# A change to a kernel

A Trainium2 kernel in raw Bass. Each change is traced through the code before it is run; then its result is given, and at the end why.

## The inputs

From the reference program:

~~~python
D_MODEL = 1024
BATCH = 1
SEQ = 128
DEPTH = 1
DEC_BATCH = 1
DEC_SEQ = 512
PAST_LEN = 128
GRID_W = 64
N_HEADS = 6
HEAD_DIM = 64
V_DIM = 2 * HEAD_DIM
ATTN_QK_WIDTH = N_HEADS * 2 * HEAD_DIM
ATTN_V_WIDTH = N_HEADS * V_DIM
N_FOURIER_GROUPS = 4
FOURIER_GROUP_DIM = 64
FOURIER_WIDTH = N_FOURIER_GROUPS * FOURIER_GROUP_DIM
IN_WIDTH = 2 * ATTN_QK_WIDTH + ATTN_V_WIDTH + FOURIER_WIDTH + 2 * D_MODEL
N_EXPERTS = 16
CAPACITY_FACTOR = 2
D_FF = 2816
ROPE_THETA = 10000.0
Q_BLOCK = 128
EPS = 1e-6
SUBLN_EPS = 1e-5
N_MOD = 6
kernel_name = 'hybrid_diffusion_diffattn_fnet_ec'
_drawn_inputs = setup_inputs
def setup_inputs(seed: int = 0) -> dict:
    key = jax.random.key(seed)
    ks = jax.random.split(key, 32)
    f32 = jnp.float32
    nrm = lambda k, shape, s: jax.random.normal(k, shape, f32) * s
    return {
        'x_prompt': nrm(ks[0], (BATCH, SEQ, D_MODEL), 1.0),
        'x_sample': nrm(ks[1], (DEC_BATCH, DEC_SEQ, D_MODEL), 1.0),
        'c': nrm(ks[2], (DEC_BATCH, D_MODEL), 1.0),
        'cache_k': nrm(ks[3], (DEC_BATCH, DEPTH, N_HEADS, PAST_LEN, 2 * HEAD_DIM), 1.0),
        'cache_v': nrm(ks[4], (DEC_BATCH, DEPTH, N_HEADS, PAST_LEN, V_DIM), 1.0),
        'c_ctx': nrm(ks[5], (D_MODEL,), 1.0),
        'w_mod': nrm(ks[6], (DEPTH, D_MODEL, N_MOD * D_MODEL), 0.5 * D_MODEL ** -0.5),
        'b_mod': nrm(ks[7], (DEPTH, N_MOD * D_MODEL), 0.02),
        'g_pre_mix': 1.0 + nrm(ks[8], (DEPTH, D_MODEL), 0.02),
        'g_post_mix': 1.0 + nrm(ks[9], (DEPTH, D_MODEL), 0.02),
        'g_pre_ffn': 1.0 + nrm(ks[10], (DEPTH, D_MODEL), 0.02),
        'g_post_ffn': 1.0 + nrm(ks[11], (DEPTH, D_MODEL), 0.02),
        'w_in': nrm(ks[12], (DEPTH, D_MODEL, IN_WIDTH), D_MODEL ** -0.5),
        'lam_q1': nrm(ks[13], (DEPTH, HEAD_DIM), 0.1),
        'lam_k1': nrm(ks[14], (DEPTH, HEAD_DIM), 0.1),
        'lam_q2': nrm(ks[15], (DEPTH, HEAD_DIM), 0.1),
        'lam_k2': nrm(ks[16], (DEPTH, HEAD_DIM), 0.1),
        'g_subln': 1.0 + nrm(ks[17], (DEPTH, V_DIM), 0.02),
        'w_proj_attn': nrm(ks[18], (DEPTH, ATTN_V_WIDTH, D_MODEL), ATTN_V_WIDTH ** -0.5),
        'w_proj_fourier': nrm(ks[19], (DEPTH, FOURIER_WIDTH, D_MODEL), FOURIER_WIDTH ** -0.5),
        'w_out': nrm(ks[20], (DEPTH, D_MODEL, D_MODEL), D_MODEL ** -0.5),
        'w_router': nrm(ks[21], (DEPTH, D_MODEL, N_EXPERTS), D_MODEL ** -0.5),
        'w_gate': nrm(ks[22], (DEPTH, N_EXPERTS, D_MODEL, D_FF), D_MODEL ** -0.5),
        'w_up': nrm(ks[23], (DEPTH, N_EXPERTS, D_MODEL, D_FF), D_MODEL ** -0.5),
        'w_down': nrm(ks[24], (DEPTH, N_EXPERTS, D_FF, D_MODEL), D_FF ** -0.5),
    }
def setup_inputs(seed=0):
    import zlib
    import numpy as np
    out = dict(_drawn_inputs(seed))
    spreads = {}
    factors = {'g_post_ffn': 8.0, 'lam_k1': 2.902, 'lam_k2': 2.874, 'g_subln': 3.295}
    for name, (base, spread) in spreads.items():
        noise = np.random.default_rng([zlib.crc32(name.encode()), seed]).standard_normal(out[name].shape)
        drawn = base * np.exp(spread * noise) if base else spread * noise
        out[name] = __import__('jax').numpy.asarray(drawn.astype(out[name].dtype))
    for name, factor in factors.items():
        out[name] = (out[name] * factor).astype(out[name].dtype)
    return out
~~~

## The kernel

This version passes the check below. Parts that the changes do not touch are left out, as marked.

~~~python
from contextlib import ExitStack
import math
import numpy as np
import concourse.bass as bass
from concourse import mybir
F32 = mybir.dt.float32
F32R = mybir.dt.float32r
U32 = mybir.dt.uint32
I32 = mybir.dt.int32
ALU = mybir.AluOpType
ACT = mybir.ActivationFunctionType
AXX = mybir.AxisListType.X
P = 128
D = 1024
KD = D // P
LAT = 512
CTX = 128
TOK = LAT + CTX
NT = TOK // P
NL = LAT // P
H = 6
DH = 64
QKV = H * 2 * DH
HALF = QKV // 2
FW = 256
# ... lines 26 to 35 left out
CT = CL + CC
NMOD = 6
NMB = NMOD * D // 512
# ... lines 39 to 44 left out
NITEM = H * NT
NG = H + 2
SB0 = 16512
def constants():
    tok = np.arange(LAT)
    half = DH // 4
# ... lines 51 to 67 left out
        return np.asarray(v, dtype=np.float32).reshape(-1, P).T
# ... lines 69 to 71 left out
def lam_rows(i):
    lam = np.concatenate([np.asarray(i[n])[0] for n in ("lam_q1", "lam_k1", "lam_q2", "lam_k2")])
    return np.tile(lam, (P, 1))
# ... lines 75 to 87 left out
def down_blocks(w_down):
    pairs = np.asarray(w_down)[0].reshape(E_, NF // 2, 2, P, D).transpose(0, 1, 3, 2, 4)
    return np.ascontiguousarray(pairs).reshape(E_, NF // 2, P, 2 * D)
def projection_blocks(w_in):
# ... lines 92 to 101 stand in the diff
def program(nc, a, o):
    w_mod, w_in, w_out = a["w_mod_blocks"], a["w_in_blocks"], a["w_out"][0]
    w_gu, w_gu_rest, w_dn = a["w_gu"], a["w_gu_rest"], a["w_dn"]
    y_prompt, y_sample, new_k, new_v = o
    with ExitStack() as ctx:
        def at(name, off, shape, dt=F32):
            return nc.alloc_sbuf_tensor_at(name, shape, dt, offset=SB0 + off)
        def sem(name):
            return ctx.enter_context(nc.semaphore(name))
        ps = ctx.enter_context(nc.psum_tensor("ps", [P, 8, 512], F32))
        xn_dram = nc.dram_tensor("xn_dram", [TOK, D], F32)
        ysum_dram = nc.dram_tensor("ysum_dram", [2 * TOK, 512], F32)
        RING = 135168
        E0 = RING + NT * D * 4
# ... lines 116 to 118 left out
        qT = at("qT", 0, [P, H, TOK])
        kT = at("kT", 15360, [P, H, KEYS])
        vr = at("vr", 33792, [P, 6, QKV])
# ... lines 122 to 128 stand in the diff
        Gs = at("Gs", 98304, [P, NT, 2, 256])
# ... lines 130 to 143 stand in the diff
        B0 = 110592
        ggrow = at("ggrow", 33792, [P, 2, D])
        row = [at(f"row{i}", B0 + 8192 + i * 4096, [P, D]) for i in range(2)]
        h2T = [at(f"h2T{i}", B0 + 16384 + i * 4096, [P, KD, P]) for i in range(2)]
        fin = at("fin", 0, [P, NT, D])
# ... lines 149 to 155 stand in the diff
        M0 = E0 + 32768
        mT = at("mT", M0, [P, KD, TOK])
        wo_hi, wo_lo = at("wo_hi", 0, [P, KD, D], F32R), at("wo_lo", E0, [P, KD, D], F32R)
# ... lines 159 to 202 left out
        idx_g = small("idx_g", [CT, 1], I32)
# ... lines 204 to 219 stand in the diff
        mod_done, mod1_ready, mod2_ready = sem("mod_done"), sem("mod1_ready"), sem("mod2_ready")
        h_even, h_odd = sem("h_even"), sem("h_odd")
        z_done, z_act, z_dve = sem("z_done"), sem("z_act"), sem("z_dve")
# ... lines 223 to 225 left out
        s_done, negm_ready, p_ready, a_ready = sem("s_done"), sem("negm_ready"), sem("p_ready"), sem("a_ready")
        aT_done, aT_ev, pv_done, o_taken, ss_done, ss_taken, o_rstd, rT_done, oT_ev = (
            sem(n) for n in ("aT_done", "aT_ev", "pv_done", "o_taken", "ss_done", "ss_taken", "o_rstd", "rT_done", "oT_ev"))
        gate_done, sig_done, pf_ev, pa_done, mg_ev = (
            sem(n) for n in ("gate_done", "sig_done", "pf_ev", "pa_done", "mg_ev"))
# ... lines 231 to 245 left out
            sem(n) for n in ("idxg_set", "idxs_set", "gathered", "scattered"))
# ... lines 247 to 253 stand in the diff
        p_chain = sem("p_chain")
        v_chain = sem("v_chain")
        x_mul, x_add = sem("x_mul"), sem("x_add")
        N_M1 = 4
# ... lines 258 to 270 stand in the diff
        def bank(u):
            return (6, 7, 4, 5)[u] if u < 4 else u % 4
# ... lines 273 to 277 left out
        QK = [u for u, x in enumerate(UNITS) if x[0] in "qk"]
        MOD_AT, MOD_T_AT = {}, {}
        behind, slot = 0, 0
        for kind, i in FLOW[N_M1:]:
            if kind == "in":
                behind, slot = min(u for u, x in enumerate(UNITS) if x[1] == i) + 1, 0
            else:
# ... lines 285 to 290 stand in the diff
        GROUPS = [[(h, NL, h % 3) for h in range(3 * g, 3 * g + 3)] for g in range(2)]
        GROUPS += [[(h, t, t) for t in range(NL)] for h in range(H)]
        items = [x for group in GROUPS for x in group]
        group_end = [sum(len(x) for x in GROUPS[:g + 1]) - 1 for g in range(NG)]
        def parts_of(i):
            return 1 if items[i][1] == NL else 2
# ... lines 297 to 314 stand in the diff
            return t if t == NL else NL - 1 - t
        def cond(t):
            return 1 if t == NL else 0
        def slab_multiplied(eng, kind, i):
            if kind == "in":
                eng.wait_ge(z_done, max(u for u, x in enumerate(UNITS) if x[1] == i) + 1)
            else:
                eng.wait_ge(mrow_done, i + 1)
# ... lines 323 to 347 left out
        def loaded(eng, kind, i):
            if kind == "in":
                eng.wait_ge(ld_slab[i % 2], 16 * (i // 2 + 2))
            elif i < 3:
                eng.wait_ge(ld_slab[i], 16)
            elif i == 3:
                eng.wait_ge(ld_slab_x, 16)
            elif i % 2 == 0:
                eng.wait_ge(ld_slab[2], 16 * ((i - N_M1) // 2 + 2))
            else:
                eng.wait_ge(ld_slab_y, 16 * ((i - N_M1) // 2 + 1))
        block = ctx.enter_context(nc.Block())
        @block.sync
        def _(sp):
            sp.dma_start(par[:, :], a["small"]).then_inc(ld_par, 16)
            for t in TILES:
                src = a["x_prompt"][0] if t == NL else a["x_sample"][0, t * P:(t + 1) * P]
                sp.dma_start(x1[:, home(t), :], src).then_inc(ld_x[t], 16)
            def load_slab(kind, i):
# ... lines 367 to 373 stand in the diff
                    elif i > N_M1 + 1:
                        slab_multiplied(sp, "mod", i - 2)
                    arrived = ld_slab[i] if i < 3 else ld_slab_x if i == 3 else (ld_slab[2], ld_slab_y)[i % 2]
                    sp.dma_start(dst[:, :, :].rearrange("p k n -> p (k n)"), w_mod[i]).then_inc(arrived, 16)
                else:
# ... lines 379 to 383 left out
                    sp.dma_start(dst[:, :, 0:n], w_in[:, c0:c0 + KD * n].rearrange("p (k n) -> p k n", k=KD)).then_inc(
# ... lines 385 to 387 left out
            sp.dma_start(rope[:, :, :, :].rearrange("p t c d -> p t (c d)"), a["rope"]).then_inc(ld_tab, 16)
            sp.dma_start(lamv[:, :], a["lam"]).then_inc(ld_lam, 16)
            for x in FLOW[N_M1:N_M1 + 3]:
# ... lines 391 to 417 stand in the diff
            sp.wait_ge(nv_stored, 16)
# ... lines 419 to 431 left out
                    sp.dma_start(dst[:, 0:1536], w_gu_rest[e, k]).then_inc(w_ld[n % RS], 16)
# ... lines 433 to 439 stand in the diff
                sp.dma_start(dst, fout[:, t, :]).then_inc(out_stored, 16)
# ... lines 441 to 536 left out
        def _(pe):
            def mm(out, lhsT, rhs, first, last, **kw):
                return pe.matmul(out, lhsT, rhs, start=first, stop=last, **kw)
# ... lines 540 to 603 left out
            def transposes(j):
# ... lines 605 to 610 left out
                src = zr[j % 3][:, :]
                for h in range(3):
                    last = pe.transpose(b[:, h * P:(h + 1) * P], src[:, h * P:(h + 1) * P], ident)
                last.then_inc(t_done, 1)
            for u, (kind, n, half, t) in enumerate(UNITS):
# ... lines 616 to 627 stand in the diff
                for i in MOD_T_AT.get(u, ()):
# ... lines 629 to 633 left out
            pe.wait_ge(ld_cache, 32)
            pe.wait_ge(ld_dft, 48)
            wait_unit(pe, 3)
            pe.wait_ge(mod_summed, NMB)
# ... lines 638 to 646 left out
            for c in range(2):
                for i in range(2 * NL):
                    t, part = divmod(i, 2)
# ... lines 650 to 693 left out
            def squares(g, i):
                pe.wait_ge(o_taken, g + 1)
                if 1 <= i:
                    pe.wait_ge(aT_ev, parts_before(min(i - 1, NITEM)))
# ... lines 698 to 700 left out
            def spread(g, i):
                pe.wait_ge(o_rstd, g + 1)
                pe.wait_ge(aT_ev, parts_before(min(i - 1, NITEM)))
                for x in range(len(GROUPS[g])):
# ... lines 705 to 727 stand in the diff
                    scores(i)
# ... lines 729 to 746 left out
                if 1 <= i <= NITEM and parts_of(i - 1) == 2:
                    turn(i - 1, 1)
# ... lines 749 to 767 stand in the diff
                                                GG1[:, c, k:k + 1].to_broadcast([P, P]), ident)
                    last.then_inc(gg_done, 1)
            def out_proj(i, part):
# ... lines 771 to 775 left out
                if i == 0 and part == 0:
                    pe.wait_ge(mg_ev, KD)
                for n in range(2):
                    for k in range(KD):
# ... lines 780 to 785 left out
                        hi, lo = mT_hi[:, k, t * P:(t + 1) * P], mT_lo[:, k, t * P:(t + 1) * P]
# ... lines 787 to 878 left out
            def inner(G, c, g):
                if G < 2:
                    x, half = divmod(c, 2)
# ... lines 882 to 929 left out
        def _(act):
# ... lines 931 to 937 left out
            def mod_copy(i):
# ... lines 939 to 942 left out
                act.activation(mrow[:, :], ps[:, 6 + i % 2, :], ACT.Copy).then_inc(mrow_ready, 1)
# ... lines 944 to 946 left out
            for k in range(1, KD, 2):
                act.wait_ge(xT_lat, k + 1)
                act.activation(hT[:, k, 0:LAT], ps[:, k % 4, :], ACT.Identity, bias=modT[:, SH1 + k, 0:1],
                               scale=A1[:, 0, k:k + 1]).then_inc(h_odd, 1)
            act.wait_ge(xT_ctx, 1)
            for k in range(4, KD):
# ... lines 953 to 958 stand in the diff
                act.wait_ge(t_done, j + 1)
                b = ps[:, 4 + j % 2, 0:HALF].rearrange("p (h t) -> p h t", h=3)
                kind, _, half, t = UNITS[QK[j]]
                h0 = 3 * half
                if kind == "q":
                    act.activation(qT[:, h0:h0 + 3, t * P:(t + 1) * P], b, ACT.Copy, scale=DH ** -0.5).then_inc(t_ev, 1)
                else:
                    act.activation(kT[:, h0:h0 + 3, P + t * P:2 * P + t * P], b, ACT.Copy).then_inc(t_ev, 1)
            for u, (kind, n, half, t) in enumerate(UNITS):
                if kind == "f" or kind == "v" or t == NL:
                    act.wait_ge(z_done, u + 1)
                if kind == "f":
                    c0, c1 = (0, LAT) if t < NL else (LAT, TOK)
                    act.activation(fT[:, half, c0:c1], ps[:, bank(u), 0:c1 - c0], ACT.Copy).then_inc(z_act, 1)
                elif kind == "v":
                    act.activation(vr[:, t + 1, half * HALF:(half + 1) * HALF], ps[:, bank(u), 0:HALF],
                                   ACT.Copy).then_inc(z_act, 1)
                elif t == NL:
# ... lines 977 to 979 left out
                    act.activation(zr[j % 3][:, :], ps[:, bank(u), 0:HALF], ACT.Copy).then_inc(z_act, 1)
                if u - 1 in QK:
# ... lines 982 to 987 stand in the diff
            for c in range(2):
                act.wait_ge(fm_done, c + 3)
                act.activation(fmT[:, c, LAT:TOK], ps[:, 2 + c, 0:CTX], ACT.Copy).then_inc(fm_ev, 1)
# ... lines 991 to 1001 left out
            def turned(i, part):
# ... lines 1003 to 1005 left out
                if g >= 1 and x == 0:
                    act.wait_ge(pv_done, g)
                j0, n = (0, 1) if parts_of(i) == 1 else ((0, 3), (3, 2))[part]
                act.activation(aT[:, j0:j0 + n, x * P:(x + 1) * P], ps[:, 4, 0:n * P].rearrange("p (j q) -> p j q", j=n),
                               ACT.Copy).then_inc(aT_ev, 1)
            def o_take(g):
                act.wait_ge(pv_done, g + 1)
                if g >= 1:
                    act.wait_ge(ss_done, g)
                    act.wait_ge(oT_ev, g)
# ... lines 1016 to 1054 stand in the diff
                act.activation(wo_hi[:, k, :], wo_sb[:, k, :], ACT.Copy).then_inc(wo_hi_ready, 1)
            for m in range(KD):
# ... lines 1057 to 1109 left out
            def result_out(e):
# ... lines 1111 to 1113 left out
                act.activation(yrB[0:64, :], ps[0:64, 4, :], ACT.Copy,
                               scale=gB[:, bass.ds(number(e), 1)]).then_inc(yb_low, 1)
# ... lines 1116 to 1132 left out
            act.wait_ge(gg2_done, 1)
            for b in range(4):
# ... lines 1135 to 1141 stand in the diff
            steps = [0]
            def link(ins):
# ... lines 1144 to 1146 left out
            for t in TILES:
                dve.wait_ge(x_rs, TILES.index(t) + 1)
                dve.tensor_scalar(xn[:, t, :], x1[:, home(t), :], rsx[:, t:t + 1], None, ALU.mult).then_inc(xn_ready, 1)
# ... lines 1150 to 1175 left out
            last.then_inc(h_even, 1)
            dve.wait_ge(ld_par, 16)
            dve.tensor_scalar(gsub[:, :], pT[:, 96:97], 1.0 - LAM_INIT, None, ALU.mult)
            dve.wait_ge(ld_lam, 16)
            for i in range(2):
                dve.tensor_tensor_reduce(zt[:, DH * i:DH * (i + 1)], lamv[:, 2 * i * DH:(2 * i + 1) * DH],
                                         lamv[:, (2 * i + 1) * DH:(2 * i + 2) * DH], 1.0, 0.0,
# ... lines 1183 to 1188 stand in the diff
                dve.wait_ge(z_done, u + 1)
                if j >= 3:
# ... lines 1191 to 1207 left out
                dve.tensor_tensor(z[:, :], z[:, :], zt[:, :], ALU.add).then_inc(z_dve, 1)
            for u, (kind, n, half, t) in enumerate(UNITS):
                if u in QK and t < NL:
# ... lines 1211 to 1216 stand in the diff
            for c in range(2):
                dve.scalar_tensor_tensor(GG1[:, c, :], modT[:, GT1:GT1 + KD, c], 0.5, pT[:, G_POST_MIX:G_POST_MIX + KD],
# ... lines 1219 to 1222 left out
            for t in range(NT):
                for c in range(2):
# ... lines 1225 to 1230 stand in the diff
                for c in range(2):
                    n = 2 * i + c
# ... lines 1233 to 1244 left out
            def mean_square(g):
                n = len(GROUPS[g])
                dve.wait_ge(ss_done, g + 1)
                dve.tensor_scalar(o_rs[:, g, 0:n], ps[:, 4, 0:n], 1.0 / (2 * DH), SUB_EPS, ALU.mult,
                                  ALU.add).then_inc(ss_taken, 1)
            def normed(g):
# ... lines 1251 to 1253 left out
                if t == NL:
                    out = oT[:, h:h + n, LAT:TOK]
                    dve.scalar_tensor_tensor(out, o_sb[:, 0:n * P].rearrange("p (j q) -> p j q", j=n), gsub[:, 0:1],
                                             ps[:, 4, 0:n * P].rearrange("p (j q) -> p j q", j=n), ALU.mult,
                                             ALU.mult).then_inc(oT_ev, 1)
# ... lines 1259 to 1273 stand in the diff
                if i - 3 in group_end:
# ... lines 1275 to 1288 stand in the diff
            def out_low(k):
# ... lines 1290 to 1299 stand in the diff
                link(dve.scalar_tensor_tensor(t_pa[:, LAT:TOK], gate[:, LAT:TOK], 1.0, ps[:, 2 + m % 2, 0:P], ALU.add,
                                              ALU.mult))
                dve.tensor_tensor(mT[:, m, :], mT[:, m, :], t_pa[:, :], ALU.add).then_inc(mg_ev, 1)
# ... lines 1303 to 1396 left out
            def tokens_scaled(e):
                dve.wait_ge(xeT_done, val(e, 1, 1))
                for c, (c0, c1) in enumerate(((0, CL), (CL, CT))):
                    src = ps[:, 6:8, 0:4 * CT].rearrange("p b (k c) -> p b k c", k=4)[:, :, :, c0:c1]
# ... lines 1401 to 1415 left out
            def turned_second(e, G):
# ... lines 1417 to 1420 left out
                for half in range(2):
                    p0 = 64 * half
                    src = ps[p0:p0 + 64, 6, 0:3 * P].rearrange("p (g y h t) -> p g y h t", g=3, y=2, h=2)[:, :, :, half, :]
# ... lines 1424 to 1455 left out
            for t in range(NT):
# ... lines 1457 to 1459 left out
                dve.tensor_tensor(fout[:, t, :], fout[:, t, :], x1[:, home(t), :], ALU.add).then_inc(f_ready, 1)
_INS = ["x_prompt", "x_sample", "c", "cache_k", "cache_v", "c_ctx", "w_mod", "b_mod", "g_pre_mix", "g_post_mix",
# ... lines 1462 to 1464 left out
def kernel(**inputs):
    import concourse.bacc as _bacc
# ... lines 1467 to 1475 stand in the diff
    given["ck"] = cached_keys(inputs["cache_k"])
    given["cv"] = cached_values(inputs["cache_v"])
# ... lines 1478 to 1481 left out
    given = {n: np.ascontiguousarray(v, dtype=np.float32) for n, v in given.items()}
# ... lines 1483 to 1489 left out
~~~

## The check

Each version is built for the chip and then run in the instruction-level simulator with its race detector on. The run must end, and the outputs must be finite and agree with the reference within bounds. A version can fail by a data race, a semaphore race, a deadlock, NaN or inf, wrong values, a read of memory that it has not written, or a refusal by the build. The simulator fills memory that was never written with NaN and refuses most reads of bytes that still belong to an earlier tile. The race detector takes semaphore waits and drains, with what follows from them, as order. Queue order serves between TensorE's matmuls and transposes, except in the row-tile case below; on another engine it does not order a compute instruction's write after an earlier compute instruction's read, whatever the distance. It also counts as data races, when nothing orders them, two engines on one PSUM bank and 32-partition quadrant, reads included; two matmuls from different row tiles of one tiling mode into one bank and quadrant; and two Pool instructions in which different Q7 cores both read or both write the same 16 partitions, the cores being counted from each operand's start partition. A wait on an engine's compute instruction covers its earlier compute instructions. Most reads of SBUF or PSUM bytes last written under another tensor's name are refused, padding included.

## Change 1, to the kernel above

~~~diff
--- before.py
+++ after.py
@@ -92,10 +92,12 @@
     w = np.asarray(w_in)[0].reshape(KD, P, -1)
     cols = [(3 * QKV, FW)] + [(i * HALF, HALF) for i in (2, 3, 0, 1, 4, 5)]
     return np.concatenate([w[:, :, c:c + n].transpose(1, 0, 2).reshape(P, KD * n) for c, n in cols], 1)
-def gate_blocks(w_in, w_fourier):
-    w = np.asarray(w_in)[0][:, 3 * QKV + FW:].reshape(KD, P, 2, KD, P).transpose(3, 1, 2, 0, 4).reshape(KD, P, 2 * KD * P)
-    f = np.asarray(w_fourier)[0].reshape(2, P, KD, P).transpose(2, 1, 0, 3).reshape(KD, P, 2 * P)
-    return np.concatenate([w, f], 2)
+def gate_blocks(w_in):
+    return np.asarray(w_in)[0][:, 3 * QKV + FW:].reshape(KD, P, 2, KD, P).transpose(3, 2, 1, 0, 4).reshape(KD, 2, P, KD * P)
+def fourier_blocks(w_fourier):
+    return np.asarray(w_fourier)[0].reshape(2, P, KD, P).transpose(2, 1, 0, 3).reshape(KD, P, 2 * P)
+def attention_blocks(w_attn):
+    return np.asarray(w_attn)[0].reshape(H, P, KD, P).transpose(2, 1, 0, 3).reshape(KD, P, H * P)
 def modulation_blocks(w_mod):
     blocks = np.asarray(w_mod)[0].reshape(KD, P, NMB, 512).transpose(2, 1, 0, 3)
     return np.ascontiguousarray(blocks).reshape(NMB, P, KD * 512)
@@ -122,7 +124,8 @@
         xn = at("xn", 52224, [P, NT, D])
         oT = at("oT", 52224, [P, H, TOK])
         fmT = at("fmT", 67584, [P, 2, TOK])
-        hT = at("hT", 72704, [P, KD, TOK])
+        hT, hT_lo = at("hT", 72704, [P, KD, TOK]), at("hT_lo", 72704, [P, KD, TOK], F32R)
+        hT_hi = at("hT_hi", RING, [P, KD, TOK], F32R)
         mrow1 = [at(f"mrow1_{i}", 46080 + i * 2048, [P, 512]) for i in range(2)]
         mrow2 = [at(f"mrow2_{i}", 52224 + i * 2048, [P, 512]) for i in range(2)]
         fT = at("fT", 93184, [P, 2, TOK])
@@ -130,14 +133,17 @@
         dftl = at("dftl", 108544, [P, NL, 2, LAT])
         dftc = at("dftc", 124928, [P, 2, CTX])
         chan = at("chan", 125952, [P, 256])
-        w_pa = at("w_pa", 93184, [P, H, D])
+        w_pa = [at(f"w_pa{m}", 15360 + m * 3072 if m < H else 41984 + (m - H) * 3072, [P, H, P]) for m in range(KD)]
         rope = at("rope", 126976, [P, NL, 2, DH])
         zr = [at(f"zr{i}", 129024 + i * 1536, [P, HALF]) for i in range(3)]
         zt = at("zt", 133632, [P, HALF])
-        gw = [at(f"gw{i}", E0 + i * 9216, [P, 18, P]) for i in range(2)]
-        aT = at("aT", E0 + 18432, [P, 5, LAT])
-        t_f = at("t_f", E0 + 28672, [P, TOK])
-        t_a = at("t_a", RING, [P, KD, TOK])
+        aT = at("aT", E0, [P, 5, LAT])
+        w_pf = [at(f"w_pf{i}", E0 + 10240 + i * 1024, [P, 2, P]) for i in range(2)]
+        gq = [at(f"gq{i}", E0 + 12288 + i * 4096, [P, KD, P]) for i in range(3)]
+        gq_lo = [at(f"gq_lo{i}", E0 + 12288 + i * 4096, [P, KD, P], F32R) for i in range(3)]
+        gq_hi = [at(f"gq_hi{i}", o_, [P, KD, P], F32R) for i, o_ in enumerate((E0 + 24576, E0 + 28672, E0 + 48128, 0))]
+        t_f = at("t_f", 113664, [P, TOK])
+        t_a = at("t_a", 93184, [P, KD, TOK])
         o_sb, o_sq = at("o_sb", 117760, [P, LAT]), at("o_sq", 119808, [P, LAT])
         t_pa = at("t_pa", 117760, [P, TOK])
         o_rs = at("o_rs", 124416, [P, NG, 4])
@@ -149,7 +155,11 @@
         fout = at("fout", 20480, [P, NT, D])
         ggrow2 = at("ggrow2", 40960, [P, 2, D])
         slab = [at(f"slab{i}", E0 + i * 16384, [P, KD, 512]) for i in range(3)]
-        slab_x, slab_y = at("slab_x", 0, [P, KD, 512]), at("slab_y", 56320, [P, KD, 512])
+        slab_x = at("slab_x", 0, [P, KD, 512])
+        slab_y = [at(f"slab_y{i}", o_, [P, KD, 512]) for i, o_ in enumerate((33792, 56320))]
+        in_slab = [at(f"in_slab{i}", E0 + i * 12288, [P, KD, HALF]) for i in range(2)]
+        in_lo = [at(f"in_lo{i}", E0 + i * 12288, [P, KD, HALF], F32R) for i in range(2)]
+        in_hi = [at(f"in_hi{i}", E0 + 24576 + i * 12288, [P, KD, HALF], F32R) for i in range(2)]
         lamv = at("lamv", E0 + 49152, [P, 4 * DH])
         sil_w = at("sil_w", E0 + 50176, [P, KD, 32])
         wo_sb = at("wo_sb", E0, [P, KD, D])
@@ -204,16 +214,20 @@
         assert SB0 + S0[0] <= 229344, S0[0]
         G_PRE_MIX, G_POST_MIX, G_PRE_FFN, G_POST_FFN, C_COL = 48, 56, 64, 72, 80
         SH1, SC1, GT1, SH2, SC2, GT2 = (KD * i for i in range(NMOD))
-        ld_par, ld_lam, ld_tab, ld_cache, ld_dft, ld_wr, ld_wp, ld_wo = (
-            sem(n) for n in ("ld_par", "ld_lam", "ld_tab", "ld_cache", "ld_dft", "ld_wr", "ld_wp", "ld_wo"))
+        ld_par, ld_lam, ld_tab, ld_cache, ld_dft, ld_wr, ld_wo = (
+            sem(n) for n in ("ld_par", "ld_lam", "ld_tab", "ld_cache", "ld_dft", "ld_wr", "ld_wo"))
         ld_x = [sem(f"ld_x{t}") for t in range(NT)]
         ld_slab = [sem(f"ld_slab{i}") for i in range(3)]
         ld_slab_x = sem("ld_slab_x")
         ld_slab_y = sem("ld_slab_y")
-        ld_gw = [sem(f"ld_gw{i}") for i in range(2)]
+        ld_gq = [sem(f"ld_gq{i}") for i in range(3)]
+        ld_wf = [sem(f"ld_wf{i}") for i in range(2)]
+        ld_wa = [sem(f"ld_wa{i}") for i in range(2)]
+        hh_ready, hl_ready, in_hi_ready, in_lo_ready, gq_hi_ready, gq_lo_ready = (
+            sem(n) for n in ("hh_ready", "hl_ready", "in_hi_ready", "in_lo_ready", "gq_hi_ready", "gq_lo_ready"))
         silu_ready = sem("silu_ready")
         x_sq, xn_ready = sem("x_sq"), sem("xn_ready")
-        lam_sum, lam_exp, lam_ready = sem("lam_sum"), sem("lam_exp"), sem("lam_ready")
+        lam_sum, lam_exp = sem("lam_sum"), sem("lam_exp")
         zero_set = sem("zero_set")
         xT_lat, xT_ctx = sem("xT_lat"), sem("xT_ctx")
         sil_zero, mrow_done, mrow_ready, mod_summed = (sem(n) for n in ("sil_zero", "mrow_done", "mrow_ready", "mod_summed"))
@@ -247,7 +261,6 @@
         pool_turn = sem("pool_turn")
         xeT_done, sil_ready, hid_ready, hidT_done, yr_ready = (
             sem(n) for n in ("xeT_done", "sil_ready", "hid_ready", "hidT_done", "yr_ready"))
-        ld_fin = [sem(f"ld_fin{t}") for t in range(NT)]
         gg2_done, gg2_ev, f_sq, f_ready, out_stored = (
             sem(n) for n in ("gg2_done", "gg2_ev", "f_sq", "f_ready", "out_stored"))
         x_rs, y_rs, x1_rs, f_rs = (sem(n) for n in ("x_rs", "y_rs", "x1_rs", "f_rs"))
@@ -258,13 +271,13 @@
         INP = [FW] + 6 * [HALF]
         FLOW = [("mod", i) for i in range(N_M1)]
         left = list(range(N_M1, NMB))
-        for n, many in enumerate((0, 2, 2, 1, 1, 1, 1)):
+        for n, many in enumerate((0, 2, 2, 2, 2, 0, 0)):
             FLOW += [("in", n)] + [("mod", left.pop(0)) for _ in range(many)]
         assert not left
         def slab_of(kind, i):
             if kind == "in":
-                return slab[i % 2]
-            return slab[i] if i < 3 else slab_x if i == 3 else (slab[2], slab_y)[i % 2]
+                return in_slab[i % 2]
+            return slab[i] if i < 3 else slab_x if i == 3 else slab_y[i % 2]
         UNITS = [("f", 0, c, t) for t in (0, NL) for c in range(2)]
         for n, kind in enumerate("kkqqvv"):
             UNITS += [(kind, 1 + n, n % 2, t) for t in range(NT)]
@@ -285,6 +298,13 @@
                 MOD_AT[behind + slot] = [i]
                 MOD_T_AT[behind + slot + 1] = [i]
                 slot += 2
+        SPLIT_AT = {}
+        for n in range(2, 7):
+            u0 = min(u for u, x in enumerate(UNITS) if x[1] == n - 1)
+            for u, piece in ((u0 + 2, 0), (u0 + 3, 1), (u0 + 3, 2), (u0 + 4, 3)):
+                SPLIT_AT.setdefault(u, []).append((n, piece))
+        def last_unit(n):
+            return max(u for u, x in enumerate(UNITS) if x[1] == n) + 1
         def wait_unit(eng, u):
             who, n = ev_of[u]
             eng.wait_ge(z_act if who == "a" else z_dve, n)
@@ -297,18 +317,26 @@
         def parts_before(i):
             return sum(parts_of(x) for x in range(i))
         SLOTS = NITEM + 4
-        PIECES = [(m, j, k) for m in range(KD) for j, n in enumerate((10, 10, 3)) for k in range(n)]
-        share = [(3, 3, 0) if i < 6 else (2, 2, 1) if i < NITEM else (7, 0, 0) for i in range(SLOTS)]
+        HT = TOK // 2
+        PIECES = [(m, j, x, k) for m in range(KD) for j, n in enumerate((KD, KD, 2)) for x in range(2) for k in range(n)]
+        share = [(6, 6, 0) if i < 6 else (3, 3, 2) if i < NITEM else (6, 0, 0) for i in range(SLOTS)]
         first_piece = [sum(sum(x) for x in share[:i]) for i in range(SLOTS + 1)]
         assert first_piece[-1] == len(PIECES)
         def pieces(i, part):
             n = first_piece[i] + sum(share[i][:part])
             return range(n, n + share[i][part])
-        def groups_done(i, part):
-            return [3 * PIECES[n][0] + PIECES[n][1] for n in pieces(i, part) if PIECES[n][2] == (9, 9, 2)[PIECES[n][1]]]
-        def gate_taken(eng, g):
-            m, j = divmod(g, 3)
-            eng.wait_ge(*((sig_done, 2 * m + j + 1) if j < 2 else (pf_ev, m + 1)))
+        def halves_done(i, part):
+            return [6 * m + 2 * j + x for m, j, x, k in (PIECES[n] for n in pieces(i, part)) if k == (KD, KD, 2)[j] - 1]
+        def splits(i):
+            return [2 * m + j + 2 for m, j, x, k in (PIECES[n] for part in range(3) for n in pieces(i, part))
+                    if j < 2 and x == 1 and k == 0 and 2 * m + j + 2 < 2 * KD]
+        def group_gone(s):
+            return 6 * (s // 2) + 2 * (s % 2) + 2
+        def high_place(s):
+            return s % 3 if s % 3 < 2 else 2 if s < 6 else 3
+        def half_taken(eng, n):
+            m, r = divmod(n, 6)
+            eng.wait_ge(*((sig_done, 4 * m + r + 1) if r < 4 else (pf_ev, 2 * m + r - 3)))
         TILES = [NL] + list(range(NL))
         LATE = list(range(NL)) + [NL]
         def home(t):
@@ -367,7 +395,7 @@
                 dst = slab_of(kind, i)
                 if kind == "mod":
                     if i == N_M1:
-                        slab_multiplied(sp, "mod", 2)
+                        sp.wait_ge(mod_done, N_M1)
                     elif i == N_M1 + 1:
                         sp.wait_ge(xT_lat, KD)
                         sp.wait_ge(xT_ctx, 1)
@@ -391,27 +419,40 @@
                 load_slab(*x)
             slab_multiplied(sp, "mod", N_M1 - 1)
             sp.dma_start(kT[:, :, 0:P], a["ck"]).then_inc(ld_cache, 16)
-            sp.dma_start(vr[:, 0, :], a["cv"]).then_inc(ld_cache, 16)
             sp.dma_start(w_r[:, :, :].rearrange("p k e -> p (k e)"), a["w_r"]).then_inc(ld_wr, 16)
             sp.dma_start(dftl[:, :, :, :], a["dftl"].rearrange("(t p) c n -> p t c n", p=P)).then_inc(ld_dft, 16)
             sp.dma_start(dftc[:, :, :], a["dftc"]).then_inc(ld_dft, 16)
             sp.dma_start(chan[:, :], a["chan"]).then_inc(ld_dft, 16)
             for x in FLOW[N_M1 + 3:]:
                 load_slab(*x)
+            slab_multiplied(sp, "mod", NMB - 2)
+            sp.dma_start(vr[:, 0, :], a["cv"]).then_inc(ld_cache, 16)
+            def attention_weights(m):
+                if m < H:
+                    sp.wait_ge(s_done, 2 * 3 + NL * (m + 1))
+                else:
+                    sp.wait_ge(pv_done, NG)
+                sp.dma_start(w_pa[m][:, :, :].rearrange("p h n -> p (h n)"), a["w_pa"][m]).then_inc(ld_wa[m // H], 16)
+            sp.wait_ge(z_done, last_unit(5))
             for m in range(KD):
+                for j in range(2):
+                    s = 2 * m + j
+                    if s >= 3:
+                        sp.wait_ge(gate_done, group_gone(s - 3))
+                    sp.dma_start(gq[s % 3][:, :, :].rearrange("p k n -> p (k n)"), a["w_gates"][m, j]).then_inc(ld_gq[s % 3], 16)
                 if m < 2:
                     sp.wait_ge(z_done, len(UNITS))
                 else:
-                    sp.wait_ge(gate_done, 3 * (m - 1))
-                if m == 2:
-                    sp.dma_start(w_pa[:, :, :], a["w_proj_attn"][0].rearrange("(h p) n -> p h n", p=P)).then_inc(ld_wp, 16)
-                sp.dma_start(gw[m % 2][:, :, :].rearrange("p k n -> p (k n)"), a["w_gates"][m]).then_inc(ld_gw[m % 2], 16)
-            sp.wait_ge(gate_done, 3 * KD)
-            sp.wait_ge(pf_ev, KD)
+                    sp.wait_ge(gate_done, 6 * (m - 1))
+                sp.dma_start(w_pf[m % 2][:, :, :].rearrange("p k n -> p (k n)"), a["w_pf"][m]).then_inc(ld_wf[m % 2], 16)
+                if m >= 4:
+                    attention_weights(m - 4)
+            for m in range(4, KD):
+                attention_weights(m)
+            sp.wait_ge(gate_done, 6 * KD)
             sp.wait_ge(oT_ev, NG)
             sp.dma_start(wo_sb[:, :, :], w_out.rearrange("(k p) n -> p k n", p=P)).then_inc(ld_wo, 16)
-            for t, m in ((NL, 1), (0, 3), (1, 4), (2, 6), (3, 7)):
-                sp.wait_ge(mg_ev, m + 1)
+            for t in LATE:
                 src = a["x_prompt"][0] if t == NL else a["x_sample"][0, t * P:(t + 1) * P]
                 sp.dma_start(x1[:, home(t), :], src).then_inc(ld_x[t], 16)
             sp.wait_ge(nk_stored, 32)
@@ -433,7 +474,7 @@
             sp.wait_ge(scattered, 16 * NT + 48 * E_)
             for t in range(NT):
                 src = ysum_dram[2 * t * P:2 * (t + 1) * P, :].rearrange("(p n) d -> p (n d)", n=2)
-                sp.dma_start(fin[:, t, :], src).then_inc(ld_fin[t], 16)
+                sp.dma_start(fin[:, t, :], src).then_inc(ld_x[t], 16)
             for t in range(NT):
                 sp.wait_ge(f_ready, t + 1)
                 dst = y_prompt[0] if t == NL else y_sample[0, t * P:(t + 1) * P]
@@ -616,12 +657,16 @@
                 if u < 4:
                     continue
                 if UNITS[u - 1][1] != n:
-                    loaded(pe, "in", n)
+                    pe.wait_ge(in_lo_ready, 4 * n)
                 if u >= 8:
                     wait_unit(pe, u - 4)
+                if n == 1:
+                    pe.wait_ge(hl_ready, t + 1)
                 for k in range(KD):
-                    last = mm(ps[:, bank(u), 0:HALF], hT[:, k, t * P:(t + 1) * P], slab_of("in", n)[:, k, 0:HALF],
-                              k == 0, k == KD - 1)
+                    hi, lo = hT_hi[:, k, t * P:(t + 1) * P], hT_lo[:, k, t * P:(t + 1) * P]
+                    mm(ps[:, bank(u), 0:HALF], hi, in_hi[n % 2][:, k, :], k == 0, False)
+                    mm(ps[:, bank(u), 0:HALF], lo, in_hi[n % 2][:, k, :], False, False)
+                    last = mm(ps[:, bank(u), 0:HALF], hi, in_lo[n % 2][:, k, :], False, k == KD - 1)
                 last.then_inc(z_done, 1)
                 if u - 1 in QK:
                     transposes(QK.index(u - 1))
@@ -705,23 +750,23 @@
                     last = pe.transpose(ps[:, 4, x * P:(x + 1) * P], o_rs[:, g, x:x + 1].to_broadcast([P, P]), ident)
                 last.then_inc(rT_done, 1)
             def gate_piece(n):
-                m, j, x = PIECES[n]
-                g = 3 * m + j
-                many = (KD, KD, 2)[j]
-                rhs = hT if j < 2 else fmT
-                lhs = gw[m % 2][:, (0, KD, 2 * KD)[j]:(KD, 2 * KD, 2 * KD + 2)[j], :]
-                if x == 0 and j == 0:
-                    pe.wait_ge(ld_gw[m % 2], 16 * (m // 2 + 1))
-                if x == 0 and g >= 2:
-                    gate_taken(pe, g - 2)
-                if x == many and g >= 1:
-                    gate_taken(pe, g - 1)
-                if x < many:
-                    mm(ps[:, 5 + g % 2, :], lhs[:, x, :], rhs[:, x, 0:LAT], x == 0, x == many - 1)
-                    return
-                for k in range(4 * (x - many), min(4 * (x - many) + 4, many)):
-                    last = mm(ps[:, 7, (g % 2) * P:(g % 2 + 1) * P], lhs[:, k, :], rhs[:, k, LAT:TOK], k == 0, k == many - 1)
-                if k == many - 1:
+                m, j, x, k = PIECES[n]
+                half, s = 6 * m + 2 * j + x, 2 * m + j
+                if k == 0 and half >= 3:
+                    half_taken(pe, half - 3)
+                out, tok = ps[:, 5 + half % 3, 0:HT], slice(x * HT, (x + 1) * HT)
+                if j == 2:
+                    if k == 0 and x == 0:
+                        pe.wait_ge(ld_wf[m % 2], 16 * (m // 2 + 1))
+                    last = mm(out, w_pf[m % 2][:, k, :], fmT[:, k, tok], k == 0, k == 1)
+                else:
+                    if k == 0 and x == 0:
+                        pe.wait_ge(gq_lo_ready, s + 1)
+                    high, low = gq_hi[high_place(s)][:, k, :], gq_lo[s % 3][:, k, :]
+                    mm(out, high, hT_hi[:, k, tok], k == 0, False)
+                    mm(out, high, hT_lo[:, k, tok], False, False)
+                    last = mm(out, low, hT_hi[:, k, tok], False, k == KD - 1)
+                if k == (KD, KD, 2)[j] - 1:
                     last.then_inc(gate_done, 1)
             for i in range(SLOTS):
                 if i < NITEM:
@@ -749,19 +794,19 @@
                 for n in pieces(i, 2):
                     gate_piece(n)
             pe.wait_ge(oT_ev, NG)
-            pe.wait_ge(ld_wp, 16)
             pe.wait_ge(p_ready, 2 * NITEM)
             for m in range(KD):
                 if m >= 2:
                     pe.wait_ge(mg_ev, m - 1)
+                pe.wait_ge(ld_wa[m // H], 16 * H if m < H else 16 * (KD - H))
                 for k in range(H):
-                    mm(ps[:, m % 2, :], w_pa[:, k, m * P:(m + 1) * P], oT[:, k, 0:LAT], k == 0, k == H - 1)
+                    mm(ps[:, m % 2, :], w_pa[m][:, k, :], oT[:, k, 0:LAT], k == 0, k == H - 1)
                 for k in range(H):
-                    last = mm(ps[:, 2 + m % 2, 0:P], w_pa[:, k, m * P:(m + 1) * P], oT[:, k, LAT:TOK], k == 0, k == H - 1)
+                    last = mm(ps[:, 2 + m % 2, 0:P], w_pa[m][:, k, :], oT[:, k, LAT:TOK], k == 0, k == H - 1)
                 last.then_inc(pa_done, 1)
                 if m == 0:
-                    gate_taken(pe, 3 * KD - 1)
-                    gate_taken(pe, 3 * KD - 2)
+                    for n in range(6 * KD - 3, 6 * KD):
+                        half_taken(pe, n)
                     for c in range(2):
                         for k in range(KD):
                             last = pe.transpose(ps[:, 4 + 2 * c + k // 4, (k % 4) * P:(k % 4 + 1) * P],
@@ -953,6 +998,24 @@
                 last = act.activation(hT[:, k, LAT:TOK], ps[:, 4 + k // 4, (k % 4) * P:(k % 4 + 1) * P], ACT.Identity,
                                       bias=modT[:, SH1 + k, 1:2], scale=A1[:, 1, k:k + 1])
             last.then_inc(h_odd, 1)
+            def in_high(n, piece):
+                if piece == 0:
+                    loaded(act, "in", n)
+                    act.wait_ge(mrow_done, 3)
+                    if n >= 3:
+                        act.wait_ge(z_done, last_unit(n - 2))
+                k = 2 * piece
+                act.activation(in_hi[n % 2][:, k:k + 2, :], in_slab[n % 2][:, k:k + 2, :], ACT.Copy).then_inc(in_hi_ready, 1)
+            act.wait_ge(h_even, KD // 2)
+            act.wait_ge(h_odd, KD // 2)
+            for t in range(NT):
+                if t == NL:
+                    act.wait_ge(h_even, KD // 2 + 1)
+                    act.wait_ge(h_odd, KD // 2 + 1)
+                act.activation(hT_hi[:, :, t * P:(t + 1) * P], hT[:, :, t * P:(t + 1) * P], ACT.Copy).then_inc(hh_ready, 1)
+                if t == 0:
+                    for piece in range(4):
+                        in_high(1, piece)
             act.wait_ge(lam_sum, 2)
             act.activation(lexp[:, :], lsum[:, :], ACT.Exp).then_inc(lam_exp, 1)
             def t_copy(j):
@@ -982,6 +1045,18 @@
                     t_copy(QK.index(u - 1))
                 for i in MOD_AT.get(u, ()):
                     mod_copy(i)
+                for x in SPLIT_AT.get(u, ()):
+                    in_high(*x)
+            def gate_high(s):
+                act.wait_ge(ld_gq[s % 3], 16 * (s // 3 + 1))
+                act.wait_ge(z_done, len(UNITS))
+                if s >= 3:
+                    act.wait_ge(gate_done, group_gone(s - 3))
+                if high_place(s) == 3:
+                    act.wait_ge(s_done, 2 * 3 + 2 * NL)
+                act.activation(gq_hi[high_place(s)][:, :, :], gq[s % 3][:, :, :], ACT.Copy).then_inc(gq_hi_ready, 1)
+            for s in range(2):
+                gate_high(s)
             for c in range(2):
                 act.wait_ge(fm_done, c + 1)
                 act.activation(fmT[:, c, 0:LAT], ps[:, c, :], ACT.Copy).then_inc(fm_ev, 1)
@@ -1016,39 +1091,40 @@
                 w = len(GROUPS[g]) * P
                 act.activation(o_sq[:, 0:w], ps[:, 4, 0:w], ACT.Square)
                 act.activation(o_sb[:, 0:w], ps[:, 4, 0:w], ACT.Copy).then_inc(o_taken, 1)
-            def half_tanh(g):
-                m, j = divmod(g, 3)
-                if j == 2:
+            def half_tanh(n):
+                m, r = divmod(n, 6)
+                if r >= 4:
                     return
-                act.wait_ge(gate_done, g + 1)
-                if j == 1 and m >= 1:
-                    act.wait_ge(pf_ev, m)
-                buf = t_a[:, KD - 1 - m, :] if j == 0 else t_f[:, :]
-                act.activation(buf[:, 0:LAT], ps[:, 5 + g % 2, :], ACT.Tanh, scale=0.5)
-                act.activation(buf[:, LAT:TOK], ps[:, 7, (g % 2) * P:(g % 2 + 1) * P], ACT.Tanh,
-                               scale=0.5).then_inc(sig_done, 1)
+                x = r % 2
+                act.wait_ge(gate_done, n + 1)
+                if r >= 2 and m >= 1:
+                    act.wait_ge(pf_ev, 2 * m - 1 + x)
+                buf = t_a[:, m, :] if r < 2 else t_f[:, :]
+                act.activation(buf[:, x * HT:(x + 1) * HT], ps[:, 5 + n % 3, 0:HT], ACT.Tanh, scale=0.5).then_inc(sig_done, 1)
             for i in range(SLOTS):
                 if i < NITEM:
                     exps(i)
                 if i - 2 in group_end:
                     o_take(group_end.index(i - 2))
-                for g in groups_done(i, 0):
-                    half_tanh(g)
+                for n in halves_done(i, 0):
+                    half_tanh(n)
                 if 1 <= i <= NITEM:
                     turned(i - 1, 0)
-                for g in groups_done(i, 1):
-                    half_tanh(g)
+                for n in halves_done(i, 1):
+                    half_tanh(n)
                 if 1 <= i <= NITEM and parts_of(i - 1) == 2:
                     turned(i - 1, 1)
-                for g in groups_done(i, 2):
-                    half_tanh(g)
+                for n in halves_done(i, 2):
+                    half_tanh(n)
+                for s in splits(i):
+                    gate_high(s)
             act.wait_ge(gg_done, 1)
             act.wait_ge(pv_done, NG)
             for b in range(4):
                 act.activation(ggrow[:, b // 2, (b % 2) * 512:(b % 2 + 1) * 512], ps[:, 4 + b, :], ACT.Copy).then_inc(gg_ev, 1)
             def merged_high(m):
                 act.wait_ge(mg_ev, m + 1)
-                act.wait_ge(gate_done, 3 * KD)
+                act.wait_ge(gate_done, 6 * KD)
                 act.activation(mT_hi[:, m, :], mT[:, m, :], ACT.Copy).then_inc(m_hi, 1)
             def out_high(k):
                 act.wait_ge(ld_wo, 16)
@@ -1135,7 +1211,7 @@
                 act.activation(ggrow2[:, b // 2, (b % 2) * 512:(b % 2 + 1) * 512], ps[:, (0, 1, 2, 7)[b], :],
                                ACT.Copy).then_inc(gg2_ev, 1)
             for t in range(NT):
-                act.wait_ge(ld_fin[t], 16)
+                act.wait_ge(ld_x[t], 48)
                 act.activation(fout[:, t, :], fin[:, t, :], ACT.Square, accum_out=ssx[:, t:t + 1]).then_inc(f_sq, 1)
         @block.vector
         def _(dve):
@@ -1183,6 +1259,19 @@
                                          ALU.mult, ALU.add, lsum[:, i:i + 1]).then_inc(lam_sum, 1)
             dve.wait_ge(lam_exp, 1)
             dve.tensor_scalar(nlam[:, :], lexp[:, 1:2], lexp[:, 0:1], LAM_INIT, ALU.subtract, ALU.subtract)
+            def in_low(n, piece):
+                dve.wait_ge(in_hi_ready, 4 * (n - 1) + piece + 1)
+                k = 2 * piece
+                dve.tensor_tensor(in_lo[n % 2][:, k:k + 2, :], in_slab[n % 2][:, k:k + 2, :],
+                                  in_hi[n % 2][:, k:k + 2, :].bitcast(F32), ALU.subtract).then_inc(in_lo_ready, 1)
+            for piece in range(4):
+                in_low(1, piece)
+            for t in range(NT):
+                dve.wait_ge(hh_ready, t + 1)
+                dve.wait_ge(z_done, 2 if t < NL else 4)
+                cols = slice(t * P, (t + 1) * P)
+                dve.tensor_tensor(hT_lo[:, :, cols], hT[:, :, cols], hT_hi[:, :, cols].bitcast(F32),
+                                  ALU.subtract).then_inc(hl_ready, 1)
             dve.wait_ge(ld_tab, 16)
             def rotate(j, u):
                 kind, n, half, t = UNITS[u]
@@ -1211,6 +1300,12 @@
                     rotate(QK.index(u), u)
                 for i in MOD_T_AT.get(u, ()):
                     mod_sum(i)
+                for x in SPLIT_AT.get(u, ()):
+                    in_low(*x)
+            def gate_low(s):
+                dve.wait_ge(gq_hi_ready, s + 1)
+                dve.tensor_tensor(gq_lo[s % 3][:, :, :], gq[s % 3][:, :, :],
+                                  gq_hi[high_place(s)][:, :, :].bitcast(F32), ALU.subtract).then_inc(gq_lo_ready, 1)
             dve.wait_ge(mod_summed, NMB)
             link(mod_bias(2 * KD, NMOD * KD))
             gain(A2, SC2, G_PRE_FFN, 1.0)
@@ -1225,6 +1320,8 @@
                     dve.wait_ge(g_done, g + 1)
                     dve.tensor_copy(Gs[:, t, c, :], ps[:, 4 + g % 3, 0:256]).then_inc(g_ev, 1)
                     g += 1
+            for s in range(2):
+                gate_low(s)
             def maxima(i):
                 w = CTX if items[i][1] == NL else P + LAT
                 dve.wait_ge(s_done, i + 1)
@@ -1259,15 +1356,16 @@
                 else:
                     dve.scalar_tensor_tensor(oT[:, h, 0:LAT], o_sb[:, :], gsub[:, 0:1], ps[:, 4, :], ALU.mult,
                                              ALU.mult).then_inc(oT_ev, 1)
-            def fourier_gated(g):
-                m, j = divmod(g, 3)
-                if j < 2:
+            def fourier_gated(n):
+                m, r = divmod(n, 6)
+                if r < 4:
                     return
-                dve.wait_ge(sig_done, 2 * m + 2)
-                dve.wait_ge(gate_done, g + 1)
-                dve.scalar_tensor_tensor(mT[:, m, 0:LAT], t_f[:, 0:LAT], 1.0, ps[:, 5 + g % 2, :], ALU.add, ALU.mult)
-                dve.scalar_tensor_tensor(mT[:, m, LAT:TOK], t_f[:, LAT:TOK], 1.0, ps[:, 7, (g % 2) * P:(g % 2 + 1) * P],
-                                         ALU.add, ALU.mult).then_inc(pf_ev, 1)
+                x = r - 4
+                tok = slice(x * HT, (x + 1) * HT)
+                dve.wait_ge(sig_done, 4 * m + 3 + x)
+                dve.wait_ge(gate_done, n + 1)
+                dve.scalar_tensor_tensor(mT[:, m, tok], t_f[:, tok], 1.0, ps[:, 5 + n % 3, 0:HT], ALU.add,
+                                         ALU.mult).then_inc(pf_ev, 1)
             for i in range(SLOTS):
                 if i < NITEM:
                     maxima(i)
@@ -1275,14 +1373,16 @@
                     mean_square(group_end.index(i - 3))
                 if i - 4 in group_end:
                     normed(group_end.index(i - 4))
-                for g in groups_done(i, 0):
-                    fourier_gated(g)
+                for n in halves_done(i, 0):
+                    fourier_gated(n)
                 if i < NITEM:
                     combine(i)
-                for g in groups_done(i, 1):
-                    fourier_gated(g)
-                for g in groups_done(i, 2):
-                    fourier_gated(g)
+                for n in halves_done(i, 1):
+                    fourier_gated(n)
+                for n in halves_done(i, 2):
+                    fourier_gated(n)
+                for s in splits(i):
+                    gate_low(s)
             def merged_low(m):
                 dve.wait_ge(m_hi, m + 1)
                 dve.tensor_tensor(mT_lo[:, m, :], mT[:, m, :], mT_hi[:, m, :].bitcast(F32), ALU.subtract).then_inc(m_lo, 1)
@@ -1290,10 +1390,10 @@
                 dve.wait_ge(wo_hi_ready, k + 1)
                 dve.tensor_tensor(wo_lo[:, k, :], wo_sb[:, k, :], wo_hi[:, k, :].bitcast(F32),
                                   ALU.subtract).then_inc(wo_lo_ready, 1)
-            dve.wait_ge(sig_done, 2 * KD)
+            dve.wait_ge(sig_done, 4 * KD)
             for m in range(KD):
                 dve.wait_ge(pa_done, m + 1)
-                gate = t_a[:, KD - 1 - m, :]
+                gate = t_a[:, m, :]
                 if m >= 1:
                     dve.wait_ge(mg_ev, m)
                 dve.scalar_tensor_tensor(t_pa[:, 0:LAT], gate[:, 0:LAT], 1.0, ps[:, m % 2, :], ALU.add, ALU.mult)
@@ -1467,9 +1567,11 @@
     from concourse.bass_utils import run_bass_kernel_spmd as _run
     nc = _bacc.Bacc("TRN2", target_bir_lowering=False, num_devices=1)
     arrays, aps = {}, {}
-    given = {n: np.ascontiguousarray(inputs[n]) for n in _INS if n in ("x_prompt", "x_sample", "w_proj_attn", "w_out")}
+    given = {n: np.ascontiguousarray(inputs[n]) for n in _INS if n in ("x_prompt", "x_sample", "w_out")}
     given["w_in_blocks"] = projection_blocks(inputs["w_in"])
-    given["w_gates"] = gate_blocks(inputs["w_in"], inputs["w_proj_fourier"])
+    given["w_gates"] = gate_blocks(inputs["w_in"])
+    given["w_pf"] = fourier_blocks(inputs["w_proj_fourier"])
+    given["w_pa"] = attention_blocks(inputs["w_proj_attn"])
     given["small"] = small_columns(inputs)
     given["lam"] = lam_rows(inputs)
     given["w_r"] = router_blocks(inputs["w_router"])
~~~

### Trace

1. Hunks in order.
- `gate_blocks` is split; `fourier_blocks` and `attention_blocks` are new.
- `hT_lo` lies over hT, `hT_hi` at RING, and `w_pa` becomes eight tensors over kT/vr.
- `w_pf`, `gq`, `gq_lo` and `gq_hi` (four places) are new; aT, t_f and t_a move.
- `slab_y` becomes two; `in_slab`, `in_lo`, `in_hi` are new.
- Semaphores ld_gq, ld_wf, ld_wa and the six `*_ready` are added; ld_fin is replaced by ld_x.
- FLOW, `SPLIT_AT`, PIECES, `share`, `splits` and `high_place` are new or changed.
- sync: slab waits, cv moved, gate and attention weights.
- PE: three-term products, and half groups in banks 5..7.
- ACT: `in_high`, `gate_high`, `half_tanh`. DVE: `in_low`, `hT_lo`, `gate_low`, `fourier_gated`.
- `kernel` passes the new arrays.

2. hT_hi and hT_lo. E0 = 135168 + 20480 = 155648, and hT_hi needs 8*640*4 = 20480 bytes, so it exactly fills RING up to E0. ACT waits `h_even` KD//2, which DVE raises after xn was made from x1, so the old x bytes are free. hT_lo is written in place of hT. Do readers remain? `dve.wait_ge(hh_ready, t + 1)` covers ACT, and `z_done` 2 or 4 covers the four f units on PE. PE then reads under the name hT_lo after `hl_ready`, t + 1. That closes.

3. Input slabs. in_slab is E0..24576 and in_hi 24576..49152; old slab2 ends at 49152. in_high(n) at piece 0 waits `mrow_done` 3 (modulation slabs 0..2 read) and, for n >= 3, `z_done` of last_unit(n-2). Does the flow feed it? in 3 is loaded after mod 7, whose load waits for mod 5. Mod 5 is multiplied at unit u0(1)+3, before in_high(3) at u0(2)+2. No cycle is seen there.

4. slab_y[0] is 33792..50176, over vr and mrow1. mod 4 waits `mod_done` N_M1. Mods 10 and 11 run in n = 4's units, before the v units (n = 5, 6) write vr; cv is loaded after `slab_multiplied(sp, "mod", NMB - 2)`. The readers are finished.

5. Gate buffers. gq is E0+12288..24576, over in_slab[1], whose last content is n = 5: sync waits `z_done` last_unit(5), which includes in_lo. gq_hi 0 and 1 wait for all units. Place 2 (E0+48128..52224) overlaps lamv, sil_w and mT rows 6 and 7, but serves only s = 2 and 5, long before those rows are written. Place 3 is offset 0, 4096 bytes, so qT head 0 and part of head 1.

6. Schedule arithmetic. A block m has 2*(8+8+2) = 36 pieces; 8 blocks give 288. Slots 0..5 take 12 each (72), slots 6..29 take 8 each (192), the last 4 take 6 each (24): 288. The assert holds.

7. Waits for the high copies, by hand.
- s = 2: m=0, j=0, x=1, piece 8, slot 0; high_place 2, no s_done wait.
- s = 5: m=1, j=1, piece 36+16+8 = 60, slot 5; place 2.
- s = 8: 2m+j+2 = 8 gives m=3, j=0, piece 108+8 = 116. Slot 6+(116-72)//8 = 11. high_place(8): 8%3 = 2 and s >= 6, so 3. ACT therefore does `act.wait_ge(s_done, 2 * 3 + 2 * NL)`, which is 14, at the end of its slot 11.

The other waits of s=8 are met: group_gone(5) = 6*2+2+2 = 16, and half 15 ends at piece 103, slot 9.

8. Who raises s_done to 14? `maxima(i)` waits `s_done, i + 1`, so there is one increment per item, and 14 needs item 13. PE calls `scores(i)` inside `if i < NITEM` of slot i, so item 13 is issued in slot 13. Can PE reach slot 13 while ACT stands at the end of slot 11?

9. PE slot 12. scores(12) can go, as exps of 10 and 11 are behind. turn(11, 0) can go: exps(11) and combine(11) precede the splits in slot 11. Item 11 is head 1, t = 1 (items 10..13 are head 1), so `parts_of` is 2 and PE also runs `turn(i - 1, 1)` in slot 12. Both parts are read by `turned` from `ps[:, 4, 0:n * P]`, n = 3 and then 2, so the second overwrites the columns of the first. PE must have ACT's turned(11, 0) before it. The body of turn is left out, but without a wait there the checked kernel would have two engines unordered in bank 4. turned(11, 0) stands in ACT's slot 12, after the stuck `gate_high(8)`.

10. The ring: ACT waits for scores(13); PE cannot pass turn(11, 1) without aT_ev from ACT; ACT's stream is in order. DVE stops as well: `gate_low(8)` waits gq_hi_ready 9. Could other PE work get round it? PE's stream is issued in program order, and the reorder window the Trainium skill gives in "TensorE: Matmul & The Clock Gate" pulls only weight loads ahead. Nothing else increments s_done.

11. Remaining places. half_taken(n-3) matches three banks 5 + n%3: halves with r<4 count 4m+r+1 in sig_done, and the others 2m+r-3 in pf_ev. t_a is 93184..113664 and t_f 113664..116224, over fT, Gs and dftl, which are finished after fm. ld_x reaches 48 with the third load. w_pa[m] for m < 6 covers kT head m (3072 bytes each) after head m's latent scores. The inputs of the split subtractions are fp32 in SBUF, and the bitcast reads use the writing tensor. Nothing there fails before slot 11.

12. Forecast. The certain finding is the wait for item 13's scores placed in ACT's slot 11, with PE needing ACT's slot 12 to get to slot 13. It holds on every schedule, since only in-order streams and fixed counts enter. One hidden part is turn's wait, which bank 4's reuse forces. A hang is forecast.

Verdict before the run: it deadlocks (chance of passing: 5 in 100).

### Result

The version deadlocked.

~~~text
DeadlockException: Deadlock detected!
simulate(): machine quiescent with 28 timeline(s) still parked — deadlock:
  core 0 I-13240: parked on SemWait { wait: SyncWait { sync_type: semaphore, id: 158, ant_name: Some("s_done"), wait_mode: sem_ge_imm, wait_value: Some(14), wait_reg: None }, receive_overhead_ns: 8 }
  core 0 I-14213: parked on SemWait { wait: SyncWait { sync_type: semaphore, id: 128, ant_name: Some("gq_hi_ready"), wait_mode: sem_ge_imm, wait_value: Some(9), wait_reg: None }, receive_overhead_ns: 7 }
  core 0 I-1501: parked on SemWait { wait: SyncWait { sync_type: semaphore, id: 167, ant_name: Some("ss_taken"), wait_mode: sem_ge_imm, wait_value: Some(3), wait_reg: None }, receive_overhead_ns: 35 }
[cut]
~~~

## Trying a fix

Steps 7, 8 and 10 found it: `s_done` 14 is the wait of `gate_high(8)` for item 13, and `gq_hi_ready` 9 is `gate_low(8)` behind it. `ss_taken` 3 fits DVE's unreached slot 12. Place 2 stays free until mT row 6, so it can serve s = 8 and 11.

~~~diff
--- before.py
+++ after.py
@@ -334,5 +334,5 @@
             return 6 * (s // 2) + 2 * (s % 2) + 2
         def high_place(s):
-            return s % 3 if s % 3 < 2 else 2 if s < 6 else 3
+            return s % 3 if s % 3 < 2 else 2 if s < 12 else 3
         def half_taken(eng, n):
             m, r = divmod(n, 6)
~~~

Place 2 then serves s = 2, 5, 8 and 11; each reuse waits for `group_gone(s - 3)`. Its last reader is half 33, while mT row 6 is first written at half 40, after `gate_done` 41. Only s = 14 takes place 3: its split is piece 224, slot 25, where item 13 is long scored. No space is added. The remaining risk is a fault later than slot 11 that the hang hid, perhaps in left-out lines. Chance of passing: 84 in 100.

The patched version passed the check.

The run confirms the cause and cures it in the simulator; the patched version was not run on a chip. No order is added and no overlap given up: `gate_high` still waits for `group_gone(s - 3)`, and the reuse of place 2 for s = 8 and 11 adds no `s_done` wait. Place 3 stays in use for s = 14, whose halves come after mT row 6 is first written.

## Why change 1 failed

The rule is in the code: a wait must not need work that lies behind the waiter. Before the change, the printed slot streams of ACT and DVE held no wait for the scores of a later slot's item; `maxima(i)` asked for item i in slot i. A chip would hang too, as engines meet only through semaphores and a held wait stops that engine's stream (chip not run).

The trace in hindsight. The forecast of a hang was right. Steps 7 and 8 decided it, and they hold.

Step 9's "turn(11, 0) can go" is likely false. The squares of group 2 likely stand in `ps[:, 4, 0:n]` until `mean_square(2)` in DVE's slot 12, and the message shows a wait for `ss_taken` 3. Step 10 names aT_ev at turn(11, 1) as what holds PE. If PE is held by such a wait, the ring closes through DVE instead, from the same cause.

Step 10 rested on turn's left-out body, as steps 9 and 12 said. The result settles that PE does not get to item 13's scores; the patched version gets past them.

To carry over. When a reused buffer gains a wait on another engine's progress counter, compute the slot of the first use and the slot that produces that count. Then check whether the producer needs anything later in the streams that the wait holds, directly or through a third engine.
